# A change to a kernel

A Trainium2 kernel in raw Bass. Each change is traced through the code before it is run; then its result is given, and at the end why.

## The inputs

From the reference program:

~~~python
D_MODEL = 2048
BATCH = 1
SEQ = 256
DEPTH = 1
N_MEM = 256
D_MIX = 2 * D_MODEL
D_SSD = D_MIX // 2
D_SC = D_MIX - D_SSD
SSD_HEADDIM = 64
SSD_HEADS = D_SSD // SSD_HEADDIM
SSD_GROUPS = 4
SSD_STATE = 128
SSD_CONV = 4
SSD_CHUNK = 256
D_XBC = D_SSD + 2 * SSD_GROUPS * SSD_STATE
DT_MIN = 1e-3
DT_MAX = 1e-1
SC_CONV = 3
SC_GROUPS = 16
XA_HEADS = 4
XA_HEADDIM = 128
D_XA = XA_HEADS * XA_HEADDIM
D_FF = ((8 * D_MODEL + 3 * 256 - 1) // (3 * 256)) * 256
NORM_EPS = 1e-5
D_IN_PROJ = D_SSD + D_XBC + SSD_HEADS + 3 * D_SC
IN_SPLITS = [D_SSD,
             D_SSD + D_XBC,
             D_SSD + D_XBC + SSD_HEADS,
             D_SSD + D_XBC + SSD_HEADS + D_SC,
             D_SSD + D_XBC + SSD_HEADS + 2 * D_SC]
D_MIX_2 = D_MODEL
D_POOL = D_MIX_2 // 4
D_HYENA = 3 * D_MIX_2 // 8
D_GMLP = D_MIX_2 - D_POOL - D_HYENA
POOL_WINDOWS = (2, 4, 8, 16)
N_POOL_GROUPS = len(POOL_WINDOWS)
POOL_GROUP_DIM = D_POOL // N_POOL_GROUPS
HYENA_GROUP_DIM = 128
CHUNK = 128
def setup_inputs(seed=0):
    out = dict(first_inputs(seed))
    for name, value in second_inputs(seed + 1).items():
        if name != "x":
            out[name + "_2"] = value
    return out
def setup_inputs(seed=0):
    import zlib
    import numpy as np
    out = dict(_drawn_inputs(seed))
    spreads = {}
    factors = {'ssd_conv_b': 3.171,
     'd_skip': 6.956,
     'ssd_norm': 4.543,
     'sc_norm': 4.616,
     'mem_norm': 8.0,
     'norm_xa': 8.0,
     'norm_ffn': 4.46,
     'pool_b_2': 6.734,
     'hy_short_b_2': 8.0,
     'hy_filt_freq1_2': 8.0,
     'hy_filt_freq2_2': 23.059,
     'gm_ln_g_2': 3.082,
     'gm_ln_b_2': 8.0,
     'ffn_conv_b_2': 5.179,
     'norm_ffn_2': 3.046}
    for name, (base, spread) in spreads.items():
        noise = np.random.default_rng([zlib.crc32(name.encode()), seed]).standard_normal(out[name].shape)
        drawn = base * np.exp(spread * noise) if base else spread * noise
        out[name] = __import__('jax').numpy.asarray(drawn.astype(out[name].dtype))
    for name, factor in factors.items():
        out[name] = (out[name] * factor).astype(out[name].dtype)
    return out
~~~

## The kernel

This version passes the check below. Parts that the changes do not touch are left out, as marked.

~~~python
import concourse.bass as bass
from concourse import mybir
F32 = mybir.dt.float32
F32R = mybir.dt.float32r
ALU = mybir.AluOpType
ACT = mybir.ActivationFunctionType
AX = mybir.AxisListType
D = 2048
FT = 44
UN = 1024
NRAW = 4
NW = 4
# ... lines 13 to 24 left out
for _n, _c in PARAMS:
# ... lines 26 to 30 left out
for _n, _c in [("X1", 8192), ("XG", 8192), ("wh", NW * UN), ("wl", NW * UN), ("A", 13824), ("raw", NRAW * UN), ("hT", 4096),
               ("T", 13 * 256), ("R", 6 * 264), ("RS", 512), ("par", NPAR), ("ident", 128), ("ones", 128), ("gg", 16)]:
# ... lines 33 to 37 left out
        self.n, self.kind, self.i, self.src, self.c = n, kind, i, src, c
        self.groups, self.X, self.w, self.kn, self.ph = groups, X, w, kn, ph
        self.pair = (n + (ph > 2)) % 2 if pair is None else pair
        self.before = self.behind = None
# ... lines 42 to 44 left out
    def wait_ge(self, sem, n):
        if self.passed.get(id(sem), 0) < n:
            self.e.wait_ge(sem, n)
            self.passed[id(sem)] = n
EVAC = ("k", "u", "c", "b", "bc", "xs", "z", "q", "gate", "up", "hv", "hx1", "hx0", "pool", "gu")
CONV = {"c": 3, "bc": 4, "xs": 4, "hv": 3, "hx1": 3, "hx0": 3, "gate2": 3, "up2": 3}
PATTERN = {2: "CCCCCSCC", 3: "SCSCSCSC"}
# ... lines 52 to 57 stand in the diff
        col = Col(len(cols), kind, i, src, c, list(groups), X, w, kn, ph, pair)
        col.before = ([None] + [d for d in cols if d.pair == col.pair])[-1]
        cols.append(col)
        if run:
            units.extend((col, g) for g in col.groups)
        return col
    side = [add("u", 0, "w_sc", 0, range(4), "1", 0, run=False), add("c", 0, "w_sc", 16, range(4), "1", 0, run=False),
            add("b", 0, "w_sc", 8, range(4), "1", 0, pair=2, run=False)]
    units.extend((col, g) for g in range(4) for col in side)
# ... lines 67 to 95 left out
    units.extend((col, 0) for col in wo[0:4])
    for g in range(4):
        units.extend((col, g) for col in side)
# ... lines 99 to 101 left out
    def group(q, ph):
        col = add("G", q, "w_gu", q - 2, (), "1", ph, w=512, pair=4, run=False)
        pattern = PATTERN.get(q, "SCSCSCSC")
        summed = iter(range(pattern.count("S")))
        plain = iter(range(pattern.count("S"), 8))
        for kind in pattern:
# ... lines 108 to 114 left out
    def ffn1(ph, wg, wu, wd, after):
# ... lines 116 to 118 left out
        for q in range(2, 2 + NG):
            col = group(q, ph)
# ... lines 121 to 128 left out
    def sums(c, chunk, ph, high=False):
        return add("t", c, "w_downp", c, [k // 2 for k in chunk[::2]], "F0", ph, w=512, kn=2, pair=c % 2 + 2 * high)
    def ffn2(ph, wg, wu, wd, after):
        done = 0
        for p in range(FT // 2):
            add("gate", 22 + p, wg, p, range(4), "1", ph)
# ... lines 135 to 146 stand in the diff
            add(kind, c, "w_in_2", base + c, range(4), "1", 3)
        if kind == "gv":
            add("gv", 0, "w_gv0", 0, range(8), "1", 3, w=512, kn=2)
            add("gv", 1, "w_gv1", 0, range(4), "1", 3)
# ... lines 151 to 155 left out
    for col in cols:
        mine = [u for u, (c, g) in enumerate(units) if c is col]
        col.first, col.last = mine[0], mine[-1]
    return cols, units
COLS, UNITS = columns()
# ... lines 161 to 167 stand in the diff
        n = len(what)
        if part(u) == "b":
            q = len(nth) // 4
            what += [(c.src, c.c, 2 * g[1]), (c.src, c.c, 2 * g[1] + 1)]
            assert n % NRAW < NRAW - 1
            slot.update({u: n + 1, u + 1: n, u + 2: n, u + 3: n})
# ... lines 174 to 185 stand in the diff
        return [("P2", (j, 0), 1), ("P4", (j, 1), 1), ("P3", (j, 0), 0), ("P8", (j, 1), 0)]
    return {"b": [("P3", ("S", 3), 0), ("P2", (2 * j + 1, 0), 1)],
            "a": [("P1", (2 * j, 0), 0)],
            "c": [("P5", ("S", 0), 0), ("P7", ("S", 2), 1)],
# ... lines 190 to 198 stand in the diff
def convs(col):
    return CONV.get(col.kind + "2" if col.kind in ("gate", "up") and col.ph == 4 else col.kind, 0)
def tables():
    ev = cv = rt = rd = 0
    EV, CV, RT, RD, prev = {}, {}, {}, {}, {}
    last = {}
    taken = {}
    for c in COLS:
        if c.kind in EVAC:
# ... lines 208 to 210 left out
        if c.kind == "r":
            rt += 2
# ... lines 213 to 219 stand in the diff
                          ("S", c.kind in ("c", "b", "bc", "xs", "gate", "up", "hx1", "pool", "gu") or (c.kind == "rn" and c.i))):
            if has:
                prev[what, c.n] = last.get((what, c.n % 2))
                last[what, c.n % 2] = c
        if c.kind in ("r", "rn"):
# ... lines 225 to 228 left out
EVN, CVN, RTN, RDN, PREV = tables()
U_OSC = [[c for c in COLS if c.src == "w_osc"][7].last, [c for c in COLS if c.src == "w_osc"][-1].last]
U_OSSD = [c for c in COLS if c.src == "w_ossd"][-1].last
U_X1 = [max(c.last for c in COLS if c.X == "1" and c.ph == ph) for ph in range(5)]
U_O = [c for c in COLS if c.src == "w_o"][-1].last
U_V = of("v")[0].last
# ... lines 235 to 245 stand in the diff
    def put(s, piece, i):
        at.setdefault(s, []).append((piece, i))
# ... lines 248 to 265 left out
    for c in GROUPS:
# ... lines 267 to 274 left out
        put(U_SUM[c.i] + 2, "gsum1", c)
        put(e + 1, "gsum2", c)
        put(e + 2, "gsum3", c)
        put(e + 2, "gsilu1", c)
# ... lines 279 to 284 stand in the diff
        put(step, "nsq", (0, p))
# ... lines 286 to 295 left out
    for st in range(2):
# ... lines 297 to 305 left out
    for c in COLS:
        e = c.last
        es = max(e + 1, {"u": 13, "c": 13, "b": 14, "hv": U_DOWN[0][-1].last + 8}.get(c.kind, 0))
        if c.kind in ("gate", "up"):
            es = max(es, U_O + 7 if c.ph == 2 else U_OUT2 + 7)
        if c.kind in EVAC:
# ... lines 312 to 332 left out
        if c.kind in ("bc", "xs"):
# ... lines 334 to 371 left out
        if c.kind == "rn":
# ... lines 373 to 379 left out
            if c.i == 7:
# ... lines 381 to 385 left out
                root(e + 4, ni, (0, 1, 1, 3 if ni == 4 else 2))
# ... lines 387 to 395 stand in the diff
                    put(e + 6, "nfin2b", 0)
                    put(e + 6, "nbc2", 0)
                    put(e + 7, "ntr2", 0)
# ... lines 399 to 405 stand in the diff
            if c.groups[0] == 16:
                put(e + 1, "hb", c)
# ... lines 408 to 418 stand in the diff
            s = of("q")[0].last
# ... lines 420 to 429 left out
        if c.kind == "up":
            if convs(c):
                put(es + 1, "conv", c)
            late = 3 if c.i == FT - 1 else 0
            if late:
                put(es + 3, "conv2", c)
            d = 1 + (c.ph == 4 or c.i > 0) + late
# ... lines 437 to 442 stand in the diff
            put(s + 6, "fw3", 0)
# ... lines 444 to 458 left out
        if c.kind in ("hv", "hx1", "hx0"):
# ... lines 460 to 510 left out
OTHER = {"nmm", "nmm2", "ntr", "ntr2", "snt", "bmm", "dt5", "cbm", "ssd0", "ssd3", "sn0", "fz1m", "fz2m", "fhm", "fkm", "ztm", "zfm", "zim",
         "gmm", "pool1", "att0", "att3", "htr", "gtr", "hb"}
# ... lines 513 to 519 stand in the diff
        if broken.get(a, set()) - {"bmm", "fhm"}:
            order += [TWOS if q == 0 else HEAD if q % 4 == 1 else EVEN for q in range(b - a)]
# ... lines 522 to 531 left out
def program(nc, T_):
# ... lines 533 to 544 left out
    XG = at("XG", 8192, F32R)
    Gf = at("Gf", 8192, F32, base="XG")
    raw = at("raw", NRAW * UN)
    wh = at("wh", NW * UN, F32R)
# ... lines 549 to 556 left out
    A = at("A", 13824)
    XM = at("XM", 13824, F32R, base="A")
    pguards = [nc.psum_tensor(f"ps{i}", [128, 512], F32) for i in range(8)]
    banks = [g.__enter__() for g in pguards]
# ... lines 561 to 565 left out
    hi, lo, mm, mm0, hbP = sem("hi"), sem("lo"), sem("mm"), sem("mm0"), sem("hbP")
    evA, evD, evS, cvA, cvV = (sem(n) for n in ("evA", "evD", "evS", "cvA", "cvV"))
    rA, rD, rP = sem("rA"), sem("rD"), sem("rP")
    mh, ml, x1h, x1l = sem("mh"), sem("ml"), sem("x1h"), sem("x1l")
    bsh, bsl, yh, yl, oh, ol, ph, pl, poh, pol, hoh, hol, guh, gul = (sem(n) for n in (
        "bsh", "bsl", "yh", "yl", "oh", "ol", "ph", "pl", "poh", "pol", "hoh", "hol", "guh", "gul"))
    sq, acc, fold, nmm, nsq, nv = (sem(n) for n in ("sq", "acc", "fold", "nmm", "nsq", "nv"))
    sq2, acc2, fold2, nmm2, fA, fv, hA, hP = (sem(n) for n in ("sq2", "acc2", "fold2", "nmm2", "fA", "fv", "hA", "hP"))
# ... lines 574 to 582 left out
    qk, sm, dv, ex, pt, ptc, pv = (sem(n) for n in ("qk", "sm", "dv", "ex", "pt", "ptc", "pv"))
    gs, pr = sem("gs"), sem("pr")
    fP, fV, fl, fsA, fsV = sem("fP"), sem("fV"), sem("fl"), sem("fsA"), sem("fsV")
    zm, zP, zA, zfP, zfA, zfV, zkV, zkG, ziP, ziV, hoV = (sem(n) for n in (
        "zm", "zP", "zA", "zfP", "zfA", "zfV", "zkV", "zkG", "ziP", "ziV", "hoV"))
# ... lines 588 to 595 stand in the diff
        return GD + sum(10 if U_SUM[d.i] else 2 for d in GROUPS[:c.i - 2])
    def P(name, i=0, p=128):
        return par[0:p, POFF[name] + i:POFF[name] + i + 1]
    def a_(off, n, p=128):
        return A[0:p, off:off + n]
    def tile(i, n=1):
        return Tt[:, 256 * i:256 * (i + n)]
    def EVb(c, i=0, n=1):
        return tile(2 * (c.n % 2) + i, n)
    def Sb(c, i=0, n=1):
        return tile(4 + 2 * (c.n % 2) + i, n)
# ... lines 607 to 609 left out
    def hp(q, st):
        return hT[:, 1024 * q + 512 * st:1024 * q + 512 * st + 512]
    def ocol(a, st, n=1):
        return vT[:, 160 + a + st:160 + a + st + n]
    gfin = lambda q: a_(4096 + 512 * q, 512)
    def bank(c, i):
        return banks[2 * c.pair + i]
# ... lines 617 to 630 left out
    Ts = Rt[:, 528:1056].rearrange("p (k n) -> p k n", k=2)[:, :, 3:259]
# ... lines 632 to 644 stand in the diff
        r, what = SLOT[u] % NRAW, part(u)
        if what == "c":
            return Tc
        if what == "d":
# ... lines 649 to 705 left out
    def kt_in(kt):
        return kt if kt < 8 else kt - 36
    def pl_in(kt):
        if kt < 8:
            return kt
        return 2 * (kt // 4) + kt % 4 // 2 + 4 if kt < FT else kt - FT + 8 + 2 * NG
# ... lines 712 to 775 left out
        return banks[4 if ni in (2, 4, 5) else 6]
# ... lines 777 to 791 left out
    def sync(e):
        w = Waits(e)
        def load(n):
            src, a, b = LOADS[n]
# ... lines 796 to 805 left out
        col, g = UNITS[0]
# ... lines 807 to 859 left out
        for st, waits, a, b in ((0, ((outA, 2),), 0, 2), (0, ((outV, 2),), 2, 4), (1, ((outV, 3),), 2, 3), (1, ((outA, 3),), 0, 1),
                                (1, ((outV, 4),), 3, 4)):
# ... lines 862 to 868 left out
    def tensor(e):
# ... lines 870 to 873 left out
        def group(u):
            c, (what, j) = UNITS[u]
            w.wait_ge(lo, halves(u))
# ... lines 877 to 884 stand in the diff
                    elif c.i == 2:
                        w.wait_ge(evD, EVN[GROUPS[0].n - (1 if key in ("P3", "P8") else 2)])
                    elif c.i == 3:
                        if key in ("P2", "P3", "P4", "P8"):
                            w.wait_ge(rD, RDN[GROUPS[0].n + (1 if key in ("P2", "P3") else 2)])
                        else:
                            w.wait_ge(pl, 10)
                    elif key in ("P2", "P3", "P4", "P8"):
                        w.wait_ge(gD, gD0(c) - (2 if U_SUM[c.i - 1] else 0))
                        w.wait_ge(pl, 8 + 2 * (c.i - 2))
                    else:
# ... lines 896 to 903 stand in the diff
                W1, W2 = (ring[:, o + 512 * half:o + 512 * half + 512] for ring in (wh, wl))
                e.matmul(b, xh, W1, start=u == first, stop=False)
                e.matmul(b, xh, W2, start=False, stop=False)
                t = e.matmul(b, xl, W1, start=False, stop=u == last)
# ... lines 908 to 918 stand in the diff
            if u == c.first and c.src == "w_o" and c.i in (1, 2):
                w.wait_ge(ol, 2 * c.i)
            elif u == c.first and c.before:
                p = c.before
                if p.kind == "v":
                    w.wait_ge(vc, 2 * p.i + 2)
                elif p.kind == "gv":
# ... lines 926 to 936 stand in the diff
                w.wait_ge(lo, halves(u))
            st, sp = u == c.first, u == c.last
            if c.src == "w_gv1":
                for kk in range(c.kn):
# ... lines 941 to 943 left out
                    b0 = (u % NW) * UN + kk * c.w
                    W1, W2 = wh[:, b0:b0 + 256], wl[:, b0:b0 + 256]
                    for i in range(2):
                        xh, xl = x[:, i * 128:i * 128 + 128], x[:, 256 + i * 128:384 + i * 128]
                        e.matmul(bank(c, i)[:, 0:256], xh, W1, start=st and kk == 0, stop=False)
# ... lines 949 to 965 stand in the diff
                    t.then_inc(mm0, 1)
            elif c.src == "w_o":
                for kk in [k for k in tiles if k < 4]:
                    X, kx, s, n = xtile(c, kk)
                    w.wait_ge(s, n)
                    xh, xl = X[:, kx * 512:kx * 512 + 256], X[:, kx * 512 + 256:kx * 512 + 512]
                    for i in range(2):
                        b0 = (u % NW) * UN + kk * 256 + 128 * i
# ... lines 974 to 976 left out
            else:
                order = ONE if c.w == 128 else ORDER[u]
                for kk, i, low in order:
# ... lines 980 to 983 left out
                    b0 = (u % NW) * UN + kk * c.w + 128 * i
# ... lines 985 to 999 left out
        def turn(dst, src, n=128, p=128):
            return e.transpose(dst, src, ident[0:p, 0:p])
        for s in STEPS:
# ... lines 1003 to 1020 left out
            for piece, i in PLAN[s]:
# ... lines 1022 to 1074 left out
                if piece == "htr":
# ... lines 1076 to 1078 left out
                    w.wait_ge(rD, RDN[RN[5][7].n])
                    if i > 1:
                        w.wait_ge(htA, 2 * i - 2)
                    for st in range(2):
# ... lines 1083 to 1089 stand in the diff
                    w.wait_ge(bsqV, j + 1)
                    if j > 1:
# ... lines 1092 to 1244 left out
    def scalar(e):
        w = Waits(e)
        def copy(out, in_, scale=1.0):
            return e.activation(out, in_, ACT.Copy, scale=scale)
# ... lines 1249 to 1254 left out
        for s in STEPS:
            for piece, i in PLAN[s]:
# ... lines 1257 to 1345 left out
                if piece == "nrs2":
                    w.wait_ge(nmm2, 2)
                    w.wait_ge(evS, EVN[[c for c in COLS if c.src == "w_up"][-1].n])
                    copy(rsb(3), banks[5][:, 256:512]).then_inc(fA, 1)
                if piece == "hscale":
                    w.wait_ge(x1l, 16 * 3 + i + 1)
                    w.wait_ge(sq, 8 * 4)
                    w.wait_ge(sq2, 16)
                    copy(hk(i), hk(i), P("norm_final", i)).then_inc(hA, 1)
                if piece == "hev":
                    q, st = i
# ... lines 1357 to 1383 stand in the diff
                        for q in range(2):
                            w.wait_ge(og, 2 * q + st + 1)
                            w.wait_ge(nv, 35 + 5 * st)
                            copy(a_(2048 * st + 512 * q, 512), hp(q, st), ocol(14, st)).then_inc(outA, 1)
                    w.wait_ge(outA, 4)
                    e.dma_start(T_["out"][:, 2560:3072], a_(2560, 512)).then_inc(d_out[2], 16)
                if piece == "vcopy":
                    w.wait_ge(*((mm, U_V + 1) if i else (mm0, 1)))
                    w.wait_ge(nv, 10)
                    copy(vv(i), bank(VC, i)[:, :], col_of(1, 4 + i, 1)).then_inc(vc, 1)
                if piece in ("ev", "res"):
                    w.wait_ge(mm, i.last + 1)
# ... lines 1396 to 1528 left out
                if piece == "gsilu":
                    for n in range(2):
                        if convs(i):
                            w.wait_ge(cvV, CVN[i.n] - 1 + n)
                        else:
                            w.wait_ge(evS, EVN[i.n] - 1 + n)
                        e.activation(Sb(i, n), Sb(i, n), ACT.Silu).then_inc(gs, 1)
                if piece == "sb0":
# ... lines 1537 to 1539 left out
                    if i:
                        w.wait_ge(sbV, SBV + 5 * i - 1)
                    for n in range(2):
                        w.wait_ge(x1l, 16 * 2 + 2 * i + n + 1)
                        copy(Rt[:, 264 * n + 3:264 * n + 259], hk(2 * i + n), P("norm_ffn", 2 * i + n)).then_inc(sbA, 1)
# ... lines 1545 to 1550 stand in the diff
                    if i.i == 2:
                        w.wait_ge(pl, 8)
                        w.wait_ge(nrs, 4)
                    copy(gU, gbank(i, "P1")[:, :]).then_inc(gE, 1)
                if piece == "gsilu1":
                    for h, buf in enumerate((gU, gW)):
                        if not U_SUM[i.i]:
                            w.wait_ge(mm, i.last + 1)
                            w.wait_ge(gT, GT + 2 * (i.i - 2))
                            w.wait_ge(pl, 8)
                            w.wait_ge(nrs, 4)
                            src = gbank(i, ("P2", "P4")[h])[:, :]
                        else:
                            w.wait_ge(gD, gD0(i) + 5 + h)
                            src = buf
# ... lines 1566 to 1572 left out
                if piece == "prodh":
                    for n in range(2):
                        kt = 2 * i.i + n
# ... lines 1576 to 1595 left out
                if piece == "fsplit":
                    w.wait_ge(fP, 8)
                    for q in range(2):
                        w.wait_ge(fV, 24 + 2 * i + q)
                        src = (dec[:, 768 * i:768 * i + 768], hf[:, 1536 * i:1536 * i + 768])[q]
# ... lines 1601 to 1643 left out
    def vector(e):
        w = Waits(e)
        def tt(out, a, b, op):
            return e.tensor_tensor(out, a, b, op)
        def ts(out, a, s1, s2, op0, op1=None):
            return e.tensor_scalar(out, a, s1, s2, op0, op1) if op1 is not None else e.tensor_scalar(out, a, s1, s2, op0)
        def stt(out, a, s1, b, op0, op1):
            return e.scalar_tensor_tensor(out, a, s1, b, op0, op1)
        for s in STEPS:
            for piece, i in PLAN[s]:
# ... lines 1654 to 1673 left out
                if piece == "td":
# ... lines 1675 to 1679 left out
                    w.wait_ge(tS, TS + 3 * q + 2)
                    tt(Td[:, 512:1024], raw[:, r + 512:r + 1024], Td[:, 0:512], ALU.subtract).then_inc(tS, 1)
                if piece == "sb1":
                    A11, A21, A12, A22 = (blk(n) for n in range(4))
                    S1, S2, S3, S4 = (blk(4 + n) for n in range(4))
                    w.wait_ge(sbA, SBA + 3 * i + 2)
                    w.wait_ge(sbV, SBV + 5 * i)
                    stt(S1, A21, -1.0, A22, ALU.mult, ALU.subtract).then_inc(sbV, 1)
                    tt(S3, A11, A21, ALU.subtract).then_inc(sbV, 1)
                    w.wait_ge(sbV, SBV + 5 * i + 1)
                    stt(S2, S1, -1.0, A11, ALU.mult, ALU.subtract).then_inc(sbV, 1)
                    w.wait_ge(sbV, SBV + 5 * i + 3)
                    tt(S4, A12, S2, ALU.subtract).then_inc(sbV, 1)
# ... lines 1693 to 1698 stand in the diff
                    tt(gV_, gU, gbank(i, "P6")[:, :], ALU.add).then_inc(gD, 1)
                    w.wait_ge(gD, d + 1)
                    tt(gW, gV_, gbank(i, "P7")[:, :], ALU.add).then_inc(gD, 1)
                if piece == "gsum1":
                    d = gD0(i)
                    w.wait_ge(gD, d + 2)
                    tt(gX, gW, gbank(i, "P5")[:, :], ALU.add).then_inc(gD, 1)
                    tt(gV_, gV_, gbank(i, "P5")[:, :], ALU.add).then_inc(gD, 1)
                if piece in ("gsum2", "gsum3"):
                    d = gD0(i)
                    w.wait_ge(mm, i.last + 1)
                    w.wait_ge(gD, d + 4)
# ... lines 1711 to 2019 left out
                if piece == "prod":
                    c = i
                    gate = COLS[c.n - 1]
                    for n in range(2):
                        kt = 2 * c.i + n
# ... lines 2025 to 2030 left out
                if piece == "prodl":
                    c = i
                    for n in range(2):
                        kt = 2 * c.i + n
# ... lines 2035 to 2078 left out
                if piece == "fsplit":
                    for q in range(2):
                        w.wait_ge(fsA, 4 + 2 * i + q)
                        w.wait_ge(fV, 24 + 2 * i + q)
                        src = (dec[:, 768 * i:768 * i + 768], hf[:, 1536 * i:1536 * i + 768])[q]
# ... lines 2084 to 2226 left out
                if piece == "tsum":
                    w.wait_ge(mm, i.last + 1)
                    first = not i.groups[0]
# ... lines 2230 to 2247 left out
                if piece == "ores":
                    c = i
                    w.wait_ge(mm, c.last + 1)
                    for st in range(2):
                        p = [d for d in U_DOWN[1] if d.c == c.c and d.n < c.n]
                        if p:
                            w.wait_ge(rD, RDN[p[-1].n] - 1 + st)
                        else:
                            w.wait_ge(htA, 2 * c.c + st + 1)
                        tt(hp(c.c, st), hp(c.c, st), bank(c, st)[:, :], ALU.add).then_inc(rD, 1)
# ... lines 2258 to 2265 stand in the diff
                    tt(ocol(8, 0, 2), ocol(0, 0, 2), ocol(2, 0, 2), ALU.add).then_inc(fv, 1)
                    w.wait_ge(fv, 9)
                    tt(ocol(8, 0, 2), ocol(8, 0, 2), ocol(4, 0, 2), ALU.add).then_inc(fv, 1)
                    w.wait_ge(fv, 10)
                    ts(ocol(8, 0, 2), ocol(8, 0, 2), MEAN, EPS[6], ALU.mult, ALU.add).then_inc(fv, 1)
# ... lines 2271 to 2276 stand in the diff
                        w.wait_ge(nv, t0 + 1)
# ... lines 2278 to 2281 left out
                        stt(u, y, v, y, ALU.mult, ALU.mult).then_inc(nv, 1)
                        w.wait_ge(nv, t0 + 4)
                        stt(y, u, 1.5, y, ALU.add, ALU.mult).then_inc(nv, 1)
# ... lines 2285 to 2291 stand in the diff
        e.memset(Rt[:, :], 0.0).then_inc(s_ones, 1)
        def add(out, a, b, op=ALU.add):
            return e.tensor_tensor(out, a, b, op)
        for s in STEPS:
            for piece, i in PLAN[s]:
                if piece == "nsq" and 0 < i[1] < 7:
# ... lines 2298 to 2300 left out
                    w.wait_ge(sq, 8 * no(ni) + p + 1)
# ... lines 2302 to 2306 left out
                if piece == "nsq2" and 0 < i < 7:
                    a0 = tile(10, 2)
                    w.wait_ge(sq2, 2 * i + 2)
                    w.wait_ge(acc2, i - 1)
                    add(a0, a0, EVb(RN[4][i], 0, 2)).then_inc(acc2, 1)
                    if i == 6:
                        w.wait_ge(acc2, 6)
                        add(a0[:, 0:256], a0[:, 0:256], a0[:, 256:512]).then_inc(acc2, 1)
                if piece == "hscale":
# ... lines 2316 to 2321 stand in the diff
                        w.wait_ge(cvV, CVN[p.n])
                    else:
                        w.wait_ge(s_ones, 2)
                    for n in range(2):
                        w.wait_ge(evS, EVN[i.n] - 1 + n)
                        add(Rb(i, n)[:, 3:259], Sb(i, n), Uo[n], ALU.mult).then_inc(cG, 1)
                if piece == "bmul":
                    for n in range(2):
                        w.wait_ge(evS, EVN[i.n] - 1 + n)
                        w.wait_ge(cvV, CVN[COLS[i.n - 1].n] - 1 + n)
                        if i.i:
                            w.wait_ge(bsl, 2 * i.i)
                        add(Vo[n], Sb(i, n), Co[n], ALU.mult).then_inc(bG, 1)
# ... lines 2335 to 2375 left out
def kernel(**inputs):
# ... lines 2377 to 2381 left out
    I = {k: np.asarray(v) for k, v in inputs.items()}
# ... lines 2383 to 2395 left out
    arr = {}
    arr["w_zx"] = pack(w_in[:, 0:5120])
    wd = np.zeros((2048, 128), f)
# ... lines 2399 to 2407 left out
        arr[n] = pack(I[n][0])
    for n in ("w_gate", "w_up"):
        arr[n] = pack(I[n][0][:, 0:1024])
    gu = np.stack([I[n][0][:, 1024:5632].reshape(16, 128, 9, 512) for n in ("w_up", "w_gate")], axis=3)
    arr["w_gu"] = np.ascontiguousarray(gu.transpose(2, 0, 1, 3, 4)).reshape(9, 16, 128, 1024)
    arr["w_in_2"] = pack(I["w_in_2"][0][:, 0:3584])
    arr["w_gv0"] = pack(I["w_in_2"][0][:, 3584:4096], 512, 2)
    arr["w_gv1"] = pack(I["w_in_2"][0][:, 4096:4352])
    arr["w_out_2"] = pack(I["w_out_2"][0])
# ... lines 2417 to 2422 stand in the diff
    arr["xT"] = fm(I["x"][0])
    arr["memT"] = fm(I["mem"][0])
    v = I["mem"][0]
    arr["mtok"] = np.ascontiguousarray(v.reshape(2, 128, 2048).transpose(1, 0, 2)).reshape(128, 4096)
# ... lines 2427 to 2457 left out
    tt = np.linspace(0.0, 1.0, 256, dtype=f)[:, None]
# ... lines 2459 to 2464 left out
    arr["f_w2"] = np.tile(arr["f_w2"], (1, 2))
# ... lines 2466 to 2477 left out
~~~

## The check

Each version is built for the chip and then run in the instruction-level simulator with its race detector on. The run must end, and the outputs must be finite and agree with the reference within bounds. A version can fail by a data race, a semaphore race, a deadlock, NaN or inf, wrong values, a read of memory that it has not written, or a refusal by the build. The simulator fills memory that was never written with NaN and refuses most reads of bytes that still belong to an earlier tile.

## Change 1, to the kernel above

~~~diff
--- before.py
+++ after.py
@@ -52,6 +52,8 @@
 NG = 9
 NS = 4
 SUMS_AT = (5, 8, 11, 18)
+DOWN = ["SCSC"] * 4 + ["CCSCSC"]
+SEVEN = [(1,2,)] * 4 + [(1,2,)]
 def columns():
     cols, units = [], []
     def add(kind, i, src, c, groups, X, ph, w=256, kn=4, pair=None, run=True):
@@ -135,12 +137,24 @@
             add("up", 22 + p, wu, p, range(4), "1", ph)
             while done < 4 and chunks[done][-1] < 2 * p:
                 turned("o", chunks[done], wd, ph)
+                seven(done, ph)
                 done += 1
         turned("o", chunks[4], wd, ph)
+        seven(4, ph)
         turned("on", chunks[5], wd, after)
     def turned(kind, chunk, wd, ph):
-        for c in range(4):
-            add(kind, c, wd, c, [k // 2 for k in chunk[::2]], "F1", ph, w=512, kn=2, pair=c if c > 1 else None)
+        for c in (2, 3):
+            add(kind, c, wd, c, [k // 2 for k in chunk[::2]], "F1", ph, w=512, kn=2, pair=2 if kind == "o" and c == 2 else 3 if kind == "o" and chunk[0] < 32 else None)
+    def seven(q, ph):
+        col = add("D", q, "w_downg", 0, (), "F1", ph, w=512, pair=5, run=False)
+        summed, plain = iter(SEVEN[q]), iter([p for p in range(len(DOWN[q])) if p not in SEVEN[q]])
+        for kind in DOWN[q]:
+            if kind == "S":
+                p = 4 * q + next(summed)
+                units.extend((col, (part, p)) for part in "bacd")
+            else:
+                p = 4 * q + next(plain)
+                units.extend((col, ("C", k)) for k in (2 * p, 2 * p + 1))
     ffn1(2, "w_gate", "w_up", "w_down", 3)
     for kind, base, n in (("hv", 8, 3), ("hx1", 5, 3), ("gv", 14, 0), ("hx0", 2, 3), ("pool", 0, 2), ("gu", 11, 3)):
         for c in range(n):
@@ -161,7 +175,7 @@
 NU = len(UNITS)
 def part(u):
     c, g = UNITS[u]
-    return g[0] if c.kind == "G" else None
+    return g[0] if c.kind in "GD" else None
 def loads():
     what, slot, free, nth = [], {}, [], {}
     for u, (c, g) in enumerate(UNITS):
@@ -174,12 +188,13 @@
             nth.update({v: q for v in range(u, u + 4)})
             free += [(u + 1, 3 * q + 1), (u + 1, 3 * q + 3)]
         elif part(u) in (None, "C"):
-            what.append((c.src, c.c, g[1] if c.kind == "G" else g - 9 if c.src == "w_down" else g))
+            what.append((c.src, c.c, g[1] if c.kind in "GD" else g - 9 if c.src == "w_down" else g))
             slot[u] = n
             free.append((u, 0))
     return what, slot, free, nth
 LOADS, SLOT, FREE, NTH = loads()
 GROUPS = [c for c in COLS if c.kind == "G"]
+SEVENS = [c for c in COLS if c.kind == "D"]
 def jobs(u):
     c, (what, j) = UNITS[u]
     if what == "C":
@@ -190,9 +205,9 @@
             "d": [("P6", ("S", 1), 0), ("P4", (2 * j + 1, 1), 1)]}[what]
 ENDS = {}
 for _u in range(NU):
-    if UNITS[_u][0].kind == "G":
+    if UNITS[_u][0].kind in "GD":
         for _key, _, _ in jobs(_u):
-            _c = UNITS[_u][0].i
+            _c = UNITS[_u][0].n
             ENDS[_c, _key] = (ENDS.get((_c, _key), (_u,))[0], _u)
 def of(kind):
     return [c for c in COLS if c.kind == kind]
@@ -213,7 +228,7 @@
             rd += 2
         if c.kind == "rn":
             rd += 2 if c.src == "w_o" else 4
-        if c.kind == "t" or c.kind in ("o", "on") and c.c < 2:
+        if c.kind in ("t", "o", "on"):
             rd += 2
         EV[c.n], CV[c.n], RT[c.n], RD[c.n] = ev, cv, rt, rd
         for what, has in (("EV", c.kind in EVAC or c.kind == "r" or (c.kind == "rn" and c.ph == 3)), ("R", convs(c)),
@@ -235,11 +250,15 @@
 U_O0 = [c for c in COLS if c.src == "w_o"][0].first
 U_DOWN = [[c for c in COLS if c.src in w] for w in (("w_downp", "w_down"), ("w_down_2",))]
 U_SUM = {c.i: max([u for u in range(c.first, c.last) if part(u) == "d"], default=None) for c in GROUPS}
+U_SEVEN = {c.i: max(u for u in range(c.first, c.last) if part(u) == "d") for c in SEVENS}
+SUMMED = sorted({UNITS[u][1][1] for u in range(NU) if part(u) == "b" and UNITS[u][0].kind == "D"})
 U_OUT2 = [c for c in COLS if c.src == "w_out_2"][-1].last
 SSD0 = {}
 def slot_reader(f, kt):
     if kt < 16:
         return U_O if f == 0 else U_OUT2
+    if f and kt - 16 < 8 * len(SEVENS):
+        return SEVENS[(kt - 16) // 8].last
     return [c for c in U_DOWN[f] if c.groups[0] * c.kn <= kt - 16 < (c.groups[-1] + 1) * c.kn][-1].last
 def schedule():
     at = {}
@@ -279,6 +298,16 @@
         put(e + 3, "gprod", c)
         put(e + 4, "gtr", c)
         put(e + 5, "gsplit", c)
+    for c in SEVENS:
+        put(U_SEVEN[c.i] + 1, "dsum0", c)
+        put(U_SEVEN[c.i] + 2, "dsum1", c)
+        put(c.last + 1, "dsum2", c)
+        put(c.last + 2, "dsum3", c)
+        put(c.last + 3, "dadd", c)
+        if c.i == 4:
+            for q in range(2):
+                put(c.last + 5, "osq", q)
+                put(c.last + 6, "ogain", q)
     for k, step in enumerate((0, 0, 1, 1, 3, 3, 4, 4, 5, 6, 6, 7)):
         put(step, "xgain", 4 + k)
     for p, step in enumerate((2, 2, 3, 4, 5, 5, 6, 7)):
@@ -387,9 +416,9 @@
                 if c.src == "w_out_2":
                     for q in range(4):
                         put(e + 14 + 8 * (q // 2), "htr", q)
-                    for q in range(2):
+                    for q in range(4):
                         for st in range(2):
-                            put(e + 15 + 2 * q + st, "hev", (q, st))
+                            put(e + 15 + 2 * (q % 2) + 8 * (q // 2) + st, "hev", (q, st))
                     put(e + 16, "gload", 0)
                 if c.ph == 3:
                     put(e + 5, "nfin2", 0)
@@ -399,7 +428,7 @@
                     put(e + 8, "nrs2", 0)
                     for k in range(16):
                         put(e + 8 + k // 2, "hscale", k)
-        if c.kind in ("o", "on") and c.c < 2:
+        if c.kind == "o" or c.kind == "on" and c.c < 3:
             put(e + 1, "ores", c)
         if c.kind == "t":
             put(e + 1, "tsum", c)
@@ -408,11 +437,11 @@
                 put(e + 2, "hadd", c)
         if c.kind == "on":
             if c.c < 3:
-                put(e + (2 if c.c < 2 else 1), "osq", c)
-                put(e + (3 if c.c < 2 else 2), "ogain", c)
+                put(e + 2, "osq", 2)
+                put(e + 3, "ogain", 2)
             if c.c == 2:
-                put(e + 2, "opre", 0)
-                put(e + 3, "opart", 0)
+                put(e + 3, "opre", 0)
+                put(e + 4, "opart", 0)
             if c.c == 3:
                 put(e + 1, "ofin", c)
         if c.kind == "v":
@@ -437,6 +466,9 @@
             put(es + d, "prod", c)
             put(es + d + 1, "prodh", c)
             put(es + d + 2, "prodl", c)
+            if c.ph == 4 and c.i - FT // 2 in SUMMED:
+                put(es + d + 1, "ds1", c)
+                put(es + d + 2, "ds2", c)
         if c.kind == "gate" and c.i == 0:
             s = U_O + 1
             put(s, "fload", 0)
@@ -513,7 +545,7 @@
 def unit_orders():
     broken = {s + 1: {piece for piece, i in PLAN[s]} & OTHER for s in STEPS if s >= 0}
     starts = sorted({0, *(s for s, other in broken.items() if other and s < NU),
-                     *(u for u in range(1, NU) if UNITS[u - 1][0].src in ("w_v", "w_o", "w_down_2", "w_downp", "w_gv1", "w_gu") and
+                     *(u for u in range(1, NU) if UNITS[u - 1][0].src in ("w_v", "w_o", "w_down_2", "w_downp", "w_gv1", "w_gu", "w_downg") and
                        UNITS[u][0].src != UNITS[u - 1][0].src)})
     order = []
     for a, b in zip(starts, starts[1:] + [NU]):
@@ -588,8 +620,8 @@
     vg_s, lnV, lnA, lnG, gP, gV, ug, um = (sem(n) for n in ("vg", "lnV", "lnA", "lnG", "gP", "gV", "ug", "um"))
     pV, pP, p2V = (sem(n) for n in ("pV", "pP", "p2V"))
     htP, htA, og, outA, outV = (sem(n) for n in ("htP", "htA", "og", "outA", "outV"))
-    tS, gE, gD, gT, sbA, sbV = ex, sm, dv, qk, pt, ptc
-    TS, GE, GD, GT, SBA, SBV = 8, 16, 16, 4, 4, 4
+    tS, gE, gD, gT, sbA, sbV, dG = ex, sm, dv, qk, pt, ptc, acc2
+    TS, GE, GD, GT, SBA, SBV, DG = 8, 16, 16, 4, 4, 4, 7
     def gE0(c):
         return GE + sum(3 if U_SUM[d.i] else 2 for d in GROUPS[:c.i - 2])
     def gD0(c):
@@ -632,13 +664,23 @@
     twos = lambda v: v.rearrange("p (k n) -> p k n", k=2)
     sums = [tile(0, 2)] + [a_(o, 512) for o in (9728, 10240, 10752, 11264, 11776, 12288, 12800)]
     Sx = lambda j: XM[:, 3584 + 1024 * j:4608 + 1024 * j]
+    dU, dV, dW, dX = (a_(11776 + 512 * i, 512) for i in range(4))
+    Sy = lambda p: [XM[:, o:o + 1024] for o in (9728, 10752, 6144)][SEVEN[min(p // 4, 4)].index(p - 4 * min(p // 4, 4))]
+    dblk = lambda n: tile(8, 2)[:, 128 * n:128 * n + 128]
     F2 = lambda k: XG[:, 512 * (k % 16):512 * (k % 16) + 1024].rearrange("p (k n) -> p k n", k=2)
     def gbank(c, key):
         if c.i == 2:
             gate, up = [d for d in COLS if d.kind in ("gate", "up") and d.ph == 2][-2:]
             return {"P2": bank(gate, 0), "P4": bank(gate, 1), "P3": bank(up, 0), "P8": bank(up, 1),
                     "P1": banks[4], "P6": banks[5], "P5": banks[6], "P7": banks[7]}[key]
+        if c.kind == "D":
+            b = 2 * (c.n % 2)
+            return banks[{"P1": b, "P6": b + 1, "P5": 2 - b, "P7": 3 - b, "P2": 4, "P3": 5, "P4": 6, "P8": 7}[key]]
         return banks[{"P1": 0, "P6": 1, "P5": 2, "P7": 3, "P2": 4, "P3": 5, "P4": 6, "P8": 7}[key]]
+    def dE0(c):
+        return GE + sum(3 if U_SUM[d.i] else 2 for d in GROUPS) + c.i
+    def dD0(c):
+        return gD0(GROUPS[-1]) + 10 + 8 * c.i
     def tbank(c, m):
         return banks[m if c.i == 2 else 4 + m]
     def source(u):
@@ -877,8 +919,17 @@
             o = (u % NW) * UN
             for key, (k, h), half in jobs(u):
                 b = gbank(c, key)[:, :]
-                first, last = ENDS[c.i, key]
-                if u == first:
+                first, last = ENDS[c.n, key]
+                if u == first and c.kind == "D":
+                    if key in ("P2", "P3", "P4", "P8"):
+                        w.wait_ge(rD, RDN[c.n - (2 if key in ("P2", "P3") or c.i == 4 else 1)])
+                        if c.i == 4:
+                            w.wait_ge(gD, dD0(c))
+                    else:
+                        w.wait_ge(evD, EVN[c.n - 3])
+                        if c.i == 4 and COLS[c.n - 1].pair == (c.n + (key in ("P5", "P7"))) % 2:
+                            w.wait_ge(rD, RDN[c.n - 1])
+                elif u == first:
                     if c.i == 2 and key in ("P1", "P6", "P5", "P7"):
                         w.wait_ge(fV, 35)
                         w.wait_ge(fl, 6)
@@ -896,8 +947,13 @@
                         pair = 0 if key in ("P1", "P6") else 1
                         w.wait_ge(rD, RDN[[d for d in COLS if d.kind in ("r", "t") and d.n < c.n and d.pair == pair][-1].n])
                 if k == "S":
-                    w.wait_ge(sbV, SBV + 5 * j + 5)
-                    xh, xl = (Sx(j)[:, p + 128 * h:p + 128 * h + 128] for p in (0, 512))
+                    m = NS + SUMMED.index(j) if c.kind == "D" else j
+                    w.wait_ge(sbV, SBV + 5 * m + 5)
+                    S = Sy(j) if c.kind == "D" else Sx(j)
+                    xh, xl = (S[:, p + 128 * h:p + 128 * h + 128] for p in (0, 512))
+                elif c.kind == "D":
+                    w.wait_ge(pl, pl_in(FT + k) + 1)
+                    xh, xl = (XG[:, 512 * (k % 16) + p + 128 * h:512 * (k % 16) + p + 128 * h + 128] for p in (0, 256))
                 else:
                     w.wait_ge(x1l, 16 * c.ph + k + 1)
                     xh, xl = (X1[:, 512 * k + p + 128 * h:512 * k + p + 128 * h + 128] for p in (0, 256))
@@ -908,11 +964,15 @@
             t.then_inc(mm, 1)
         def unit(u, tiles=range(8), halves_=(0, 1)):
             c, g = UNITS[u]
-            if c.kind == "G":
+            if c.kind in "GD":
                 return group(u)
             if u == c.first and c.behind and U_SUM[c.behind.i]:
                 w.wait_ge(gE, gE0(c.behind) + 1)
                 w.wait_ge(gD, gD0(c.behind) + (4 if c.pair % 2 else 1))
+            if u == c.first and c.n > 1 and c.n < len(COLS) and "D" in (COLS[c.n - 1].kind, COLS[c.n - 2].kind):
+                d = [d for d in SEVENS if d.n < c.n][-1]
+                w.wait_ge(gE, dE0(d) + 1)
+                w.wait_ge(gD, dD0(d) + (1 if c.n == d.n + 1 else 4))
             if u == c.first and c.kind == "t" and c.pair > 1:
                 w.wait_ge(fV, 35)
                 w.wait_ge(fl, 6)
@@ -926,11 +986,8 @@
                     w.wait_ge(vg_s, 2 * p.i + 2)
                 elif p.kind == "dt":
                     w.wait_ge(dtV, 1)
-                elif p.kind in ("r", "rn", "t"):
+                elif p.kind in ("r", "rn", "t", "o", "on"):
                     w.wait_ge(rD, RDN[p.n])
-                elif p.kind in ("o", "on"):
-                    if p.c < 2:
-                        w.wait_ge(rD, RDN[p.n])
                 else:
                     w.wait_ge(evD, EVN[p.n])
             if u > 1:
@@ -949,17 +1006,22 @@
                         e.matmul(bank(c, i)[:, 0:256], xh, W2, start=False, stop=False)
                         t = e.matmul(bank(c, i)[:, 0:256], xl, W1, start=False, stop=sp and kk == c.kn - 1)
             elif c.w == 512:
-                goes = c.kind in ("o", "on") and c.c > 1
+                if u == c.first and c.pair > 1 and c.kind in ("o", "on"):
+                    d = [d for d in SEVENS if d.n < c.n]
+                    if d:
+                        w.wait_ge(gD, dD0(d[-1]) + 8)
+                    else:
+                        w.wait_ge(htA, 8)
                 for kk in range(c.kn):
                     X, kx, s, n = xtile(c, g * c.kn + kk)
                     w.wait_ge(s, n)
                     b0 = (u % NW) * UN + kk * 512
                     for i in halves_:
                         xh, xl = (X[:, kx * 512 + o + 128 * i:kx * 512 + o + 128 * i + 128] for o in (0, 256))
-                        e.matmul(bank(c, i)[:, :], xh, wh[:, b0:b0 + 512], start=not goes and st and kk == 0, stop=False)
+                        e.matmul(bank(c, i)[:, :], xh, wh[:, b0:b0 + 512], start=st and kk == 0, stop=False)
                         e.matmul(bank(c, i)[:, :], xh, wl[:, b0:b0 + 512], start=False, stop=False)
                         t = e.matmul(bank(c, i)[:, :], xl, wh[:, b0:b0 + 512], start=False,
-                                     stop=sp and kk == c.kn - 1 and (not goes or c.kind == "on"))
+                                     stop=sp and kk == c.kn - 1)
                 if u == NU - 1 and halves_[-1] == 0:
                     t.then_inc(mm0, 1)
                 if u == U_V and halves_[-1] == 0:
@@ -1083,7 +1145,7 @@
                         b = banks[4 + 2 * (i % 2) + st]
                         for n in range(4):
                             t = e.matmul(b[:, 128 * n:128 * n + 128], hk(4 * i + n)[:, 128 * st:128 * st + 128], ident[:, :],
-                                         start=n == 0, stop=i < 2 and n == 3, is_transpose=True)
+                                         start=n == 0, stop=n == 3, is_transpose=True)
                     t.then_inc(htP, 1)
                 if piece == "bmm":
                     j = i.i
@@ -1357,27 +1419,25 @@
                     w.wait_ge(htP, q + 1)
                     w.wait_ge(x1l, 16 * 4 + 4 * q + 4)
                     w.wait_ge(sq, 8 * 4 + 2 * q + 2)
-                    copy(hp(q, st), banks[4 + 2 * q + st][:, :]).then_inc(htA, 1)
+                    copy(hp(q, st), banks[4 + 2 * (q % 2) + st][:, :]).then_inc(htA, 1)
                 if piece == "osq":
                     for st in range(2):
-                        if i.c < 2:
-                            w.wait_ge(rD, RDN[i.n] - 1 + st)
-                            src = hp(i.c, st)
+                        if i < 2:
+                            w.wait_ge(dG, DG + 4 * (len(SEVENS) - 1) + 2 * i + st + 1)
                         else:
-                            w.wait_ge(mm, i.last + 1)
-                            src = bank(i, st)[:, :]
-                        if i.c:
-                            w.wait_ge(sq, 39 + 2 * i.c + st)
-                        e.activation(tile(8 + 2 * st, 2), src, ACT.Square, accum_out=ocol(2 * i.c, st)).then_inc(sq, 1)
+                            w.wait_ge(rD, RDN[COLS[-2].n] - 1 + st)
+                        if i:
+                            w.wait_ge(sq, 39 + 2 * i + st)
+                        e.activation(tile(8 + 2 * st, 2), hp(i, st), ACT.Square, accum_out=ocol(2 * i, st)).then_inc(sq, 1)
                 if piece == "opre":
                     w.wait_ge(s_ones, 1)
                     w.wait_ge(nv, 30)
                     e.activation(vT[:, 8:9], ones[:, 0:1], ACT.Sqrt)
                 if piece == "ofin":
                     for st in range(2):
-                        w.wait_ge(*((mm, NU) if st else (mm0, 2)))
+                        w.wait_ge(rD, RDN[i.n] - 1 + st)
                         w.wait_ge(sq, 45 + st)
-                        e.activation(tile(8 + 2 * st, 2), bank(i, st)[:, :], ACT.Square, accum_out=ocol(6, st)).then_inc(sq, 1)
+                        e.activation(tile(8 + 2 * st, 2), hp(3, st), ACT.Square, accum_out=ocol(6, st)).then_inc(sq, 1)
                         w.wait_ge(sq, 47 + st)
                         w.wait_ge(fv, 11)
                         e.activation(ocol(12, st), ocol(6, st), ACT.Sqrt, bias=ocol(8, st), scale=MEAN).then_inc(nsq, 1)
@@ -1545,6 +1605,15 @@
                 if piece == "sb2":
                     w.wait_ge(sbV, SBV + 5 * i + 4)
                     copy(twos(Sx(i)[:, 0:512]), Ts).then_inc(sbA, 1)
+                if piece == "ds2":
+                    m = NS + SUMMED.index(i.i - FT // 2)
+                    w.wait_ge(sbV, SBV + 5 * m + 4)
+                    copy(Sy(i.i - FT // 2)[:, 0:512], tile(8, 2)).then_inc(sbA, 1)
+                if piece == "dsum0":
+                    w.wait_ge(mm, U_SEVEN[i.i] + 1)
+                    if i.i:
+                        w.wait_ge(dG, DG + 4 * i.i)
+                    copy(dU, gbank(i, "P1")[:, :]).then_inc(gE, 1)
                 if piece == "gsum0":
                     w.wait_ge(mm, U_SUM[i.i] + 1)
                     w.wait_ge(gT, GT + 2 * (i.i - 2))
@@ -1693,6 +1762,40 @@
                 if piece == "sb2":
                     w.wait_ge(sbA, SBA + 3 * i + 3)
                     tt(twos(Sx(i)[:, 512:1024]), Ts, twos(Sx(i)[:, 0:512].bitcast(F32)), ALU.subtract).then_inc(sbV, 1)
+                if piece == "ds1":
+                    m = NS + SUMMED.index(i.i - FT // 2)
+                    A11, A21, A12, A22 = (Sb(i, n)[:, 128 * h:128 * h + 128] for n in range(2) for h in range(2))
+                    S1, S2, S3, S4 = (dblk(n) for n in range(4))
+                    w.wait_ge(pr, kt_in(2 * i.i + 1) + 1)
+                    w.wait_ge(sbA, SBA + 3 * NS + m - NS)
+                    w.wait_ge(sbV, SBV + 5 * m)
+                    stt(S1, A21, -1.0, A22, ALU.mult, ALU.subtract).then_inc(sbV, 1)
+                    tt(S3, A11, A21, ALU.subtract).then_inc(sbV, 1)
+                    w.wait_ge(sbV, SBV + 5 * m + 1)
+                    stt(S2, S1, -1.0, A11, ALU.mult, ALU.subtract).then_inc(sbV, 1)
+                    w.wait_ge(sbV, SBV + 5 * m + 3)
+                    tt(S4, A12, S2, ALU.subtract).then_inc(sbV, 1)
+                if piece == "ds2":
+                    m = NS + SUMMED.index(i.i - FT // 2)
+                    w.wait_ge(sbA, SBA + 3 * NS + m - NS + 1)
+                    tt(Sy(i.i - FT // 2)[:, 512:1024], tile(8, 2), Sy(i.i - FT // 2)[:, 0:512].bitcast(F32), ALU.subtract).then_inc(sbV, 1)
+                if piece == "dsum0":
+                    d = dD0(i)
+                    w.wait_ge(gE, dE0(i) + 1)
+                    tt(dV, dU, gbank(i, "P6")[:, :], ALU.add).then_inc(gD, 1)
+                    w.wait_ge(gD, d + 1)
+                    tt(dW, dV, gbank(i, "P7")[:, :], ALU.add).then_inc(gD, 1)
+                if piece == "dsum1":
+                    d = dD0(i)
+                    w.wait_ge(gD, d + 2)
+                    tt(dX, dW, gbank(i, "P5")[:, :], ALU.add).then_inc(gD, 1)
+                    tt(dV, dV, gbank(i, "P5")[:, :], ALU.add).then_inc(gD, 1)
+                if piece in ("dsum2", "dsum3"):
+                    d = dD0(i)
+                    w.wait_ge(mm, i.last + 1)
+                    w.wait_ge(gD, d + 4)
+                    for buf, key in ((dU, "P2"), (dW, "P4")) if piece == "dsum2" else ((dV, "P3"), (dX, "P8")):
+                        tt(buf, buf, gbank(i, key)[:, :], ALU.add).then_inc(gD, 1)
                 if piece == "gsum0":
                     d = gD0(i)
                     w.wait_ge(gE, gE0(i) + 1)
@@ -2258,8 +2361,8 @@
                 if piece == "ogain":
                     w.wait_ge(d_b2, 96)
                     for st in range(2):
-                        w.wait_ge(sq, 41 + 2 * i.c + st)
-                        tt(hp(i.c, st), hp(i.c, st) if i.c < 2 else bank(i, st)[:, :], gfin(i.c), ALU.mult).then_inc(og, 1)
+                        w.wait_ge(sq, 41 + 2 * i + st)
+                        tt(hp(i, st), hp(i, st), gfin(i), ALU.mult).then_inc(og, 1)
                 if piece == "opart":
                     w.wait_ge(sq, 46)
                     w.wait_ge(fv, 8)
@@ -2271,6 +2374,9 @@
                 if piece == "ofin":
                     for st in range(2):
                         v, u, y, t0 = ocol(10, st), ocol(12, st), ocol(14, st), 30 + 5 * st
+                        w.wait_ge(*((mm, NU) if st else (mm0, 2)))
+                        w.wait_ge(rD, RDN[[d for d in U_DOWN[1] if d.c == 3 and d.n < i.n][-1].n])
+                        tt(hp(3, st), hp(3, st), bank(i, st)[:, :], ALU.add).then_inc(rD, 1)
                         w.wait_ge(sq, 47 + st)
                         w.wait_ge(fv, 11)
                         stt(v, ocol(6, st), MEAN, ocol(8, st), ALU.mult, ALU.add).then_inc(nv, 1)
@@ -2285,7 +2391,7 @@
                         w.wait_ge(nv, t0 + 5)
                         w.wait_ge(og, 5 + st)
                         ts(a_(2048 * st + 1024, 512), hp(2, st), y, None, ALU.mult).then_inc(outV, 1)
-                        stt(a_(2048 * st + 1536, 512), bank(i, st)[:, :], y, gfin(3), ALU.mult, ALU.mult).then_inc(outV, 1)
+                        stt(a_(2048 * st + 1536, 512), hp(3, st), y, gfin(3), ALU.mult, ALU.mult).then_inc(outV, 1)
     def gpsimd(e):
         w = Waits(e)
         e.memset(ones[:, :], 1.0).then_inc(s_ones, 1)
@@ -2316,6 +2422,13 @@
                     w.wait_ge(hA, i + 1)
                     w.wait_ge(nrs, 5)
                     add(hk(i), hk(i), rsb(4), ALU.mult).then_inc(hP, 1)
+                if piece == "dadd":
+                    w.wait_ge(htA, 4)
+                    for n, buf, q, st in ((5, dU, 0, 0), (6, dW, 0, 1), (7, dV, 1, 0), (8, dX, 1, 1)):
+                        w.wait_ge(gD, dD0(i) + n)
+                        if i.i:
+                            w.wait_ge(dG, DG + 4 * i.i)
+                        add(hp(q, st), hp(q, st), buf).then_inc(dG, 1)
                 if piece == "cmul":
                     p = PREV["R", i.n]
                     if p:
@@ -2417,6 +2530,8 @@
     arr["w_gate_2"] = pack(I["ffn_w_up_2"][0][:, 0:5632])
     arr["w_val_2"] = pack(I["ffn_w_up_2"][0][:, 5632:])
     arr["w_down_2"] = pack(I["ffn_w_down_2"][0], 512, 2)
+    dg = I["ffn_w_down_2"][0][:, 0:1024].reshape(44, 128, 2, 512)
+    arr["w_downg"] = np.ascontiguousarray(dg[:, :, ::-1]).reshape(1, 44, 128, 1024)
     arr["gfin"] = np.ascontiguousarray(I["norm_final_2"]).reshape(1, 2048)
     def fm(x):
         return np.ascontiguousarray(x.T.reshape(-1, 128, 256).transpose(1, 0, 2)).reshape(128, -1)
~~~

### Trace

1. Hunks in order.
 - Constants `DOWN` and `SEVEN` are added.
 - `turned` now adds only c=2,3. `seven` adds a column D (pair 5, `w_downg`).
 - `part`, `loads` and `ENDS` are widened, and `SEVENS` is added. `ENDS` is keyed by `c.n`.
 - `rd` counts every t/o/on. `U_SEVEN`, `SUMMED` and `slot_reader` are added or extended.
 - The schedule gains dsum0–3, dadd, ds1 and ds2. osq, ogain, opre and opart move. hev runs for q=0..3.
 - `dG` aliases `acc2` with base 7.
 - Buffers: dU..dX at A 11776..13824, `Sy` in A, `dblk` in tile(8,2).
 - `gbank`, `dE0`, `dD0`, the tensor waits, and the start/stop flags of o/on change.
 - The scalar, vector and gpsimd pieces follow, then the host array `w_downg`.

2. Units. `DOWN[0]="SCSC"` with `SEVEN[0]=(1,2)`: S at p=1, C at p=0, S at p=2, C at p=3. Each S is four units and two loads. Each C is two units (`2*p, 2*p+1`) and two loads. D1 gives S at p=5,6. D4 "CCSCSC" gives C 16, 19, S 17, C 20, S 18, C 21. All 22 pairs appear once. Does `assert n % NRAW < NRAW - 1` break? A D takes 8 loads (D4 takes 12), and between two D's come 8 loads per gate/up pair plus the o units of two equal columns. These additions are all even. With an even start n is 0 or 2 mod 4 and the assert holds; the start is not printed, and nothing printed makes it odd.

3. Algebra. `dg[:, :, ::-1]` puts columns 512..1023 in half 0 and 0..511 in half 1. `jobs` sends half 1 to P2/P4 and half 0 to P3/P8. dsum2 adds P2 to dU and P4 to dW; dsum3 adds P3 to dV and P8 to dX. dadd adds dU and dW into q=0 (st 0, 1) and dV and dX into q=1. The halves agree. ds1 takes `Sb(i, n)` in the order A11, A21, A12, A22 (n is the k tile, h the token half) and forms S1..S4 exactly as sb1 does. Then C11=P1+P2, C12=P1+P6+P5+P3, C21=P1+P6+P7+P4, C22=P1+P6+P7+P5. The values close.

4. sbA/sbV counts. Four old sums use 3 sbA and 5 sbV each. ds uses 1 sbA and 5 sbV (four in ds1, one in ds2). For m=4 ds1 waits sbA SBA+12 and sbV SBV+20; ds2 scalar waits SBV+24, vector waits SBA+13, PE waits SBV+25. For m=13 the pattern is the same. Same-engine reads after writes (S2 of S1, S4 of S2) have waits. Counts close.

5. Does `Sy` get overwritten while PE reads it? p=1 and p=5 share offset 9728. The D0 test fires when `chunks[0][-1] < 2 * p`. The first four chunks cover k 0..31 (the pair test `chunk[0] < 32` agrees with this); at eight each D0 stands after p=4 and before p=5. ds1 for p=5 depends on `pr` of that up, whose evacuation waits `mm` past its last unit, so past D0 in PE order. MATMULs complete in order, as the Trainium skill's TensorE page says. p=9, 13 and 17 follow D1, D2 and D3 likewise. Closed by that chain.

6. `Sb` reuse. ds1 reads the product at es+d+1 on vector; prodl follows at es+d+2 on the same engine and increments `pl`. The lines that overwrite `Sb` are left out; a writer gated on `pl` is ordered behind ds1. `Sy` at 9728..11776 and dU..dX at 11776..13824 do not meet each other, gfin (4096..6144) or the out buffers (0..4096). Older contents of A are behind the phase-4 norm. Where Td and Tc lie is left out.

7. XG ring. k=16 overwrites slot 0 at p=8, and `slot_reader` returns D0.last, later than the o readers of that chunk. k=40..43 wait on D3. PE waits `pl` k+27 before reading tile k. No cycle, since each D precedes the up that needs its slots.

8. PSUM. For D with n even, P1, P6, P5, P7 are banks 0..3; odd swaps the pairs. Preceding columns are gate n-4, up n-3, o2 n-2, o3 n-1. `evD, EVN[c.n - 3]` frees banks 0..3. P2/P3 (4, 5) wait o2's rD; P4/P8 (6, 7) wait o3's. The next o2 and o3 wait `gD, dD0(d[-1]) + 8`, all eight dsum adds. In D4, o3 has the default pair n%2, i.e. P1/P6, and the wait `rD, RDN[c.n - 1]` fires for those; banks 6, 7 wait `gD, dD0(c)`. After a D, column n+1 uses P1/P6 and waits gE+1 and gD+1; column n+2 uses P5/P7 and waits gD+4. Every reader is covered. First o: htA 8, the total of the eight hev copies.

9. dadd and dU. acc2 gets six increments from nsq2 and one fold, 7, all on gpsimd. Each dadd adds 4. dsum0 waits `dG, DG + 4 * i.i` before rewriting dU, and vector's dV follows through gE. gpsimd reads only SBUF, so no PSUM rule is touched. rD counts: each o and on adds 2, with on c=3 adding its two in ofin. hev for q=3 waits sq 40; osq 0 brings 41, 42, osq 1 43, 44, osq 2 45, 46, ofin 47, 48. ogain and ofin match.

10. Tail order, where moved steps could deadlock. osq 0,1 stand at D4.last+5, ogain at +6. With r units in each "on" column, osq 2 stands at +r+2 and waits sq 43 from osq 1; opart is at +r+4 and ofin at +2r+1. r=3: osq 2 at +5 is put after the SEVENS loop, hence behind osq 0,1; ogain 2 at +6 likewise; opart and ofin both at +7, opart put first. r=4 is looser. With r=2, osq 2 at +4 would precede osq 1 on scalar, a deadlock. The size of `chunks[5]` is left out. Nothing printed sets r below 3, and the chosen offsets meet exactly at r=3. This stays the one open question.

11. Other deadlocks. The first D unit "b" waits rD of o2 (ores at o2.last+1), and "d" waits o3 (ores at o3.last+1, the D's first step). dsum0 sits at U_SEVEN+1 and needs only units already issued. hev for q=2,3 (steps +23..+26) needs htr at +22, which waits htA 2 and 4 from earlier steps. No cycle.

12. Weighing. Algebra, counts, bank hand-offs and slot reuse all close. The riskiest new access is the PE write of banks 4..7 shared by o, D and hev, closed by `w.wait_ge(gD, dD0(d[-1]) + 8)` and the htA wait. The remaining doubt is a deadlock in the tail if the last chunk has only two units per column. A pass is the forecast.

Verdict before the run: it passes the check (chance of passing: 69 in 100).

### Result

The version failed with a data race.

~~~text
PsumBankConflict: PSUM bank conflict (core 0): DVE READ(ps6) and the earlier PE WRITE(ps6) both use PSUM bank 6, partitions 0-31, and nothing orders them: the earlier instruction is PE instruction #11878 and engine DVE is only synchronized with PE instructions through #11866.
Prior Instruction I-15344 :  PE Matmult out=[dt.float32@ps6_set:[[512, 128], [1, 512]]] in=[dt.float32r@wh_54_set+2048:[[4096, 128], [1, 512]], dt.float32r@XM_64_set+10240:[[13824, 128], [1, 128]]] start_tensor_calc=False stop_tensor_calc=False tile_size=(128, 128) tile_position=(0, 0) 
Current Instruction I-22853 : DVE TensorTensor wait:S[rD]>=223 out=[dt.float32@hT_49_set+3072:[[4096, 128], [1, 512]]] in=[dt.float32@hT_49_set+3072:[[4096, 128], [1, 512]], dt.float32@ps6_set:[[512, 128], [1, 512]]] op=AluOpType.add  update:S[rD]++1
~~~

## Trying a fix

The message sets a DVE add into hT+3072, which is `hp(3, 0)`, against an earlier PE write of ps6. The PE's stationary slice XM+10240 is `Sy` at 9728 plus 512, the low half of S1, and wh+2048 starts a slot, so half 0: the "c" unit's P5 job. The D map never gives P5 bank 6. But `gbank` tests `c.i == 2` first, a test written for the first G. `seven(2, ph)` makes a D with i 2, which takes G's map: P5 is bank 6. Its PE wait is still `evD, EVN[c.n - 3]`, so it can write bank 6 before `ores` of o3 has read it. The change added the D case below that test. The test must admit only G; extra waits would leave D2 on the wrong banks for later columns too.

~~~diff
--- before.py
+++ after.py
@@ -670,5 +670,5 @@
     F2 = lambda k: XG[:, 512 * (k % 16):512 * (k % 16) + 1024].rearrange("p (k n) -> p k n", k=2)
     def gbank(c, key):
-        if c.i == 2:
+        if c.kind == "G" and c.i == 2:
             gate, up = [d for d in COLS if d.kind in ("gate", "up") and d.ph == 2][-2:]
             return {"P2": bank(gate, 0), "P4": bank(gate, 1), "P3": bank(up, 0), "P8": bank(up, 1),
~~~

D2 now takes the same parity map as D0 and D1, whose waits match: P5 goes to banks 0 to 3, freed by `evD`, and banks 4 to 7 wait for `rD`. The first G keeps its own map, and no count or space changes. D3, D4 and the tail come after the reported conflict, so a second fault there may have been hidden, chiefly the order of osq if the last chunk is short. A pass is likelier than not. Chance of passing: 73 in 100.

The patched version passed the check.

The pass confirms that the one-line test removes the conflict and that the sums, order and tail agree; the patched version was not run on a chip. It cures the fault: the D with `i` 2 takes the D map that its waits were written for, no wait is added and no overlap given up. The first G is unaffected. `tbank` also tests `c.i == 2`, but no printed piece calls it for a D, so nothing there needs mending.

## Why change 1 failed

The rule is order per bank and quadrant: the Trainium skill's PSUM page says that accesses of two engines to one bank and quadrant at the same time collide, and that the hardware does not arbitrate them. Before the change only G columns reached `gbank`, so `i` equal to 2 named one column, with waits of its own in `group(u)`. A chip can be harmed: nothing keeps P5's `start` from overwriting a sum not yet read.

The trace in hindsight. Step 8 went wrong: "For D with n even, P1, P6, P5, P7 are banks 0..3; odd swaps the pairs". It read the added branch of `gbank` without asking whether control reaches it for every D, so "Every reader is covered" fails for `i` = 2. `SEVENS` runs over `i` = 0 to 4, and evaluating `gbank` for the middle one would have shown the mismatch.

The same column also breaks step 8's hand-off after a D. Banks 0 to 3 then hold P2, P4, P3 and P8, read in dsum2 and dsum3, while the next two columns wait for that D's sums only up to gD+1 and gD+4. The failing run stopped before that, so this part was never seen to fail; the patched version removes it too.

Step 12 repeats the error: it says that the bank hand-offs close, and it counts banks 4 to 7 as closed by waits that stand only at the o columns and do not wait for `ores` of o3.

Step 10's open deadlock question was no fault: the patched version keeps that schedule and its run ended.

To carry over. When a new kind of column joins a helper that already branches on an index, evaluate the branches in order for every index value of the new kind. Then compare each returned PSUM bank with the wait chosen for that key.
